# A change to a kernel

A Trainium2 kernel in Tile for eight cores. Each change is traced through the code before it is run; then its result is given, and at the end why.

## The inputs

From the reference program:

~~~python
D_MODEL = 2048
BATCH = 1
SEQ = 256
DEPTH = 1
HEAD_DIM = 128
N_HEADS_TOTAL = D_MODEL // HEAD_DIM
NA_HEADS = N_HEADS_TOTAL // 2
GQA_HEADS = N_HEADS_TOTAL - NA_HEADS
GQA_KV_HEADS = max(1, GQA_HEADS // 4)
NA_WIDTH = NA_HEADS * HEAD_DIM
GQA_WIDTH = GQA_HEADS * HEAD_DIM
GQA_KV_WIDTH = GQA_KV_HEADS * HEAD_DIM
MIX_WIDTH = NA_WIDTH + GQA_WIDTH
IN_PROJ_WIDTH = 3 * NA_WIDTH + GQA_WIDTH + 2 * GQA_KV_WIDTH
GRID_W = 64
NA_KH_MAX = 8
NA_KW = 16
Q_BLOCK = 128
ROPE_THETA = 10000.0
D_FF = ((8 * D_MODEL // 3) + 255) // 256 * 256
CONV_W = 3
EPS = 1e-6
kernel_name = "hybrid_natten_gqa_convffn_encoder"
_drawn_inputs = setup_float32
def setup_float32(seed: int = 0) -> dict:
    key = jax.random.key(0)
    ks = jax.random.split(key, 16)
    f32 = jnp.float32
    def nrm(k, shape, scale):
        return jax.random.normal(k, shape, f32) * scale
    def gain(k, shape):
        return 1.0 + 0.02 * jax.random.normal(k, shape, f32)
    return {
        "x": jax.random.normal(ks[0], (BATCH, SEQ, D_MODEL), f32),
        "ln1_g": gain(ks[1], (DEPTH, D_MODEL)),
        "w_in": nrm(ks[2], (DEPTH, D_MODEL, IN_PROJ_WIDTH), D_MODEL ** -0.5),
        "na_rpb": nrm(ks[3], (DEPTH, NA_HEADS, 2 * NA_KH_MAX - 1, 2 * NA_KW - 1), 0.1),
        "q_norm_g": gain(ks[4], (DEPTH, HEAD_DIM)),
        "k_norm_g": gain(ks[5], (DEPTH, HEAD_DIM)),
        "na_out_g": gain(ks[6], (DEPTH, NA_WIDTH)),
        "gqa_out_g": gain(ks[7], (DEPTH, GQA_WIDTH)),
        "w_out": nrm(ks[8], (DEPTH, MIX_WIDTH, D_MODEL), MIX_WIDTH ** -0.5),
        "ln2_g": gain(ks[9], (DEPTH, D_MODEL)),
        "w_up": nrm(ks[10], (DEPTH, D_MODEL, 2 * D_FF), D_MODEL ** -0.5),
        "conv_w": nrm(ks[11], (DEPTH, CONV_W, 2 * D_FF), CONV_W ** -0.5),
        "conv_b": nrm(ks[12], (DEPTH, 2 * D_FF), 0.02),
        "w_down": nrm(ks[13], (DEPTH, D_FF, D_MODEL), D_FF ** -0.5),
        "final_g": gain(ks[14], (D_MODEL,)),
    }
def setup_float32(seed=0):
    import zlib
    import numpy as np
    out = dict(_drawn_inputs(seed))
    spreads = {}
    factors = {'q_norm_g': 5.338,
     'k_norm_g': 4.671,
     'na_out_g': 5.085,
     'gqa_out_g': 5.213,
     'ln2_g': 4.785,
     'conv_b': 5.165,
     'final_g': 2.792}
    for name, (base, spread) in spreads.items():
        noise = np.random.default_rng([zlib.crc32(name.encode()), seed]).standard_normal(out[name].shape)
        drawn = base * np.exp(spread * noise) if base else spread * noise
        out[name] = __import__('jax').numpy.asarray(drawn.astype(out[name].dtype))
    for name, factor in factors.items():
        out[name] = (out[name] * factor).astype(out[name].dtype)
    return out
def setup_inputs():
    return {k: jnp.asarray(v).astype(jnp.bfloat16) for k, v in setup_float32(0).items()}
~~~

## The kernel

This version passes the check below.

~~~python
import numpy as np
import ml_dtypes
from concourse import bass, mybir
from concourse.libnrt import PhysicalAddress, get_dma_mask_from_physical, logical_to_physical_core_id
AF = mybir.ActivationFunctionType
ALU = mybir.AluOpType
AX = mybir.AxisListType
BF = mybir.dt.bfloat16
FH = mybir.dt.float16
F32 = mybir.dt.float32
ET = mybir.EngineType
ALL8 = ("core_a", "core_b", "hbm")
COL8 = ("hbm", "core_a", "core_b")
D = 2048
EPS = 1e-6
SC = float(128 ** -0.5)
def input_shard_spec():
    return {
        "x": (None, None, "hbm"),
        "ln1_g": (None, "hbm"),
        "w_in": (None, "hbm", None),
        "na_rpb": (None, ALL8, None, None),
        "na_out_g": (None, ALL8),
        "gqa_out_g": (None, ALL8),
        "w_out": (None, None, COL8),
        "ln2_g": (None, COL8),
        "w_down": (None, None, COL8),
        "final_g": (COL8,),
    }
def _tables():
    t = np.arange(256)
    row, col = (t // 64).astype(np.float32), (t % 64).astype(np.float32)
    inv = 1.0 / (np.float32(10000.0) ** (np.arange(0, 64, 2, dtype=np.float32) / 64))
    ang = np.concatenate([row[:, None] * inv[None], col[:, None] * inv[None]], -1)
    cos, sin = np.cos(ang), np.sin(ang)
    cs = np.stack([cos, sin], 1).reshape(2, 128, 2, 64).transpose(1, 0, 2, 3).reshape(128, 256)
    c = np.arange(64)
    st = np.clip(c - 8, 0, 48)
    inside = (c[None] >= st[:, None]) & (c[None] < st[:, None] + 16)
    mask = np.where(inside, 0.0, -1.0).astype(np.float32)
    mask = np.concatenate([mask[::-1], mask[::-1]], 0)
    flip = np.kron(np.eye(2), np.eye(64)[::-1])
    return [np.ascontiguousarray(a.astype(np.float16)) for a in (cs, np.concatenate([mask, flip], 1))]
def kernel(tc, ins, outs):
    nc = tc.nc
    out = outs[0]
    PE, DV, AC, GP, SP = nc.tensor, nc.vector, nc.scalar, nc.gpsimd, nc.sync
    ident_d = nc.inline_tensor(np.eye(128, dtype=ml_dtypes.bfloat16), name="ident_c")
    tab_d, tab2_d = [nc.inline_tensor(a, name=f"tab_c{i}") for i, a in enumerate(_tables())]
    scr = nc.dram_tensor("rpb_scr", [15, 128], BF)
    with (
        tc.sbuf_pool(name="sb", bufs=1) as sb,
        tc.sbuf_pool(name="wk", bufs=2) as wk,
        tc.psum_pool(name="ps", bufs=1) as ps,
    ):
        def T(shape, dt, name, tag=None):
            return sb.tile(shape, dt, name=name, tag=tag or name)
        def acc(shape, dt=F32, bufs=5):
            return ps.tile(shape, dt, name="acc", tag="acc", bufs=bufs)
        def tpt(shape, dt=BF):
            return ps.tile(shape, dt, name="tp", tag="tp", bufs=2)
        ctx = tc.manual_schedule(engines={ET.PE, ET.Activation, ET.DVE, ET.Pool})
        ctx.__enter__()
        wz = T([128, 256], BF, "wz")
        DV.memset(wz[:], 0.0)
        wm = ps.tile([128, 256], F32, name="wm", tag="wm", bufs=1)
        def warm(n):
            for _ in range(n):
                PE.matmul(wm[:], wz[:, 0:128], wz[:], start=True, stop=True)
        warm(18)
        xf = T([128, 2, 1024], BF, "xf")
        xv = ins["x"][0].rearrange("(t p) c -> p t c", p=128)
        ident = T([128, 128], BF, "ident")
        GP.dma_start(out=ident[:], in_=ident_d[:])
        tv = T([12, 128], BF, "tv")
        GP.dma_start(out=tv[0:8, :], in_=ins["ln1_g"][0].rearrange("(k p) -> k p", p=128))
        for e, t in ((SP, 0), (AC, 1)):
            e.dma_start(out=xf[:, t], in_=xv[:, t])
        AC.preload_act_table_set("natural_log_exp_and_others")
        pid = nc.sync.partition_id()
        pid_a = nc.scalar.partition_id()
        pid_v = nc.vector.partition_id()
        eps = T([128, 1], F32, "eps")
        DV.memset(eps[:], EPS)
        ones_b = T([128, 1], BF, "ones_b")
        DV.memset(ones_b[:], 1.0 / 1024)
        ones_f = T([128, 128], F32, "ones_f")
        DV.memset(ones_f[:], 1.0)
        win = T([128, 8, 1280], BF, "win", "big")
        wi = ins["w_in"][0].rearrange("(k p) c -> p k c", p=128)
        pr = pid // 2
        kv = pid // 4
        CH = ((0, 3), (3, 3), (6, 2))
        def load_in(c, w, ks, src):
            SP.dma_start(out=win[:, ks, c:c + w], in_=wi[:, ks, bass.ds(src, w)])
        tab = T([128, 256], FH, "tab")
        tab2 = T([128, 192], FH, "tab2")
        for k0, kn in CH:
            ks = slice(k0, k0 + kn)
            load_in(1024, 256, ks, pr * 256 + 3072)
            for i in range(2):
                load_in(768 + i * 128, 128, ks, kv * 128 + 4096 + i * 256)
        for i in range(2):
            for k0, kn in CH:
                load_in(i * 256, 256, slice(k0, k0 + kn), pr * 256 + i * 1024)
            if i == 0:
                SP.dma_start(out=tab[:], in_=tab_d[:])
        rp = T([15, 128], BF, "rp")
        GP.memset(rp[:], 0.0)
        GP.dma_start(out=rp[:, 48:79], in_=ins["na_rpb"][0, 0])
        GP.dma_start(out=tv[8:10, :], in_=ins["ln2_g"][0].rearrange("(k p) -> k p", p=128))
        GP.dma_start(out=tv[10:11, :], in_=ins["na_out_g"][:, :])
        GP.dma_start(out=tv[11:12, :], in_=ins["gqa_out_g"][:, :])
        identf = T([128, 128], F32, "identf")
        GP.tensor_copy(identf[:], ident[:])
        gqk = T([128, 2, 128], BF, "gqk")
        braw = T([128, 2, 4, 64], BF, "braw")
        identh = T([128, 128], FH, "identh")
        flip = T([128, 128], BF, "flip")
        mask = T([128, 64], F32, "mask")
        bias = T([128, 2, 4, 64], BF, "bias")
        gqf = T([128, 2, 128], F32, "gqf")
        gqn = T([128, 2, 128], F32, "gqn")
        Ct = T([128, 2, 2, 128], FH, "Ct")
        St = T([128, 2, 2, 128], FH, "St")
        def tables0():
            GP.dma_start(out=scr[:, :], in_=rp[:])
            GP.dma_start(out=gqk[:, 0, :], in_=ins["q_norm_g"][0:1, :].broadcast_to([128, 128]))
            GP.dma_start(out=gqk[:, 1, :], in_=ins["k_norm_g"][0:1, :].broadcast_to([128, 128]))
            GP.tensor_copy(identh[:], ident[:])
            GP.tensor_scalar(out=gqf[:, 0], in0=gqk[:, 0], scalar1=SC, scalar2=None, op0=ALU.mult)
            GP.tensor_copy(gqf[:, 1], gqk[:, 1])
        def bloads():
            SP.dma_start(out=tab2[:], in_=tab2_d[:])
            for qb in range(2):
                for r in range(2):
                    src = bass.AP(tensor=scr, offset=(7 - 2 * qb - r) * 128, ap=[[1, 64], [128, 4], [1, 64]])
                    SP.dma_start(out=braw[64 * r:64 * r + 64, qb], in_=src)
        def tables():
            cst = tab[:].rearrange("p (t a c) -> p t a c", t=2, a=2)
            gv_ = gqf[:].rearrange("p q (i two) -> p q i two", two=2)
            gn_ = gqn[:].rearrange("p q (i two) -> p q i two", two=2)
            GP.tensor_scalar(out=gqn[:], in0=gqf[:], scalar1=-1.0, scalar2=None, op0=ALU.mult)
            for t in range(2):
                sv = St[:, t].rearrange("p q (i two) -> p q i two", two=2)
                cv = Ct[:, t].rearrange("p q (i two) -> p q i two", two=2)
                for e in range(2):
                    GP.tensor_tensor(out=cv[:, :, :, e], in0=cst[:, t, 0].unsqueeze(1).broadcast_to([128, 2, 64]), in1=gv_[:, :, :, e], op=ALU.mult)
                    GP.tensor_tensor(out=sv[:, :, :, e], in0=cst[:, t, 1].unsqueeze(1).broadcast_to([128, 2, 64]), in1=(gv_ if e else gn_)[:, :, :, 1 - e], op=ALU.mult)
        def btables():
            GP.tensor_copy(flip[:], tab2[:, 64:192])
            GP.tensor_scalar(out=mask[:], in0=tab2[:, 0:64], scalar1=1e30, scalar2=None, op0=ALU.mult)
            GP.tensor_tensor(out=bias[:].rearrange("p a b c -> p (a b) c"), in0=braw[:].rearrange("p a b c -> p (a b) c"),
                             in1=mask[:].unsqueeze(1).broadcast_to([128, 8, 64]), op=ALU.add)
        wout = T([128, 16, 256], BF, "wout")
        wo = ins["w_out"][0].rearrange("(k p) c -> p k c", p=128)
        wup = T([128, 16, 1408], BF, "wup")
        wtl = T([128, 16, 128], BF, "wtl")
        wu = ins["w_up"][0].rearrange("(k p) c -> p k c", p=128)
        cw = T([8, 704], BF, "cw")
        cwi, cbi = ins["conv_w"][0], ins["conv_b"]
        fg = T([128, 256], BF, "fg")
        small = []
        for h in range(2):
            small.append((cw[h * 4:h * 4 + 3, :], cwi[:, bass.ds(pid * 704 + h * 5632, 704)]))
            small.append((cw[h * 4 + 3:h * 4 + 4, :], cbi[0:1, bass.ds(pid * 704 + h * 5632, 704)]))
        def load_up(part, pairs):
            c0, cn = ((0, 384), (384, 320))[part]
            for k2 in pairs:
                for h in range(2):
                    SP.dma_start(out=wup[:, 2 * k2:2 * k2 + 2, h * 704 + c0:h * 704 + c0 + cn], in_=wu[:, 2 * k2:2 * k2 + 2, bass.ds(pid * 704 + h * 5632 + c0, cn)])
        rs = T([128, 2], F32, "rs")
        rqk = T([128, 2, 256], FH, "rqk")
        rgg = T([128, 2, 384], FH, "rgg")
        rvv = T([128, 2, 128], FH, "rvv")
        e_na = T([128, 8, 256], FH, "e_na")
        e_gq = T([128, 2, 8, 128], FH, "e_gq")
        e_sn = T([128, 8, 2], F32, "e_sn")
        e_sg = T([128, 8, 2], F32, "e_sg")
        e_x = T([128, 2, 2, 8, 128], BF, "e_x")
        e_s2 = T([128, 8, 2], F32, "e_s2")
        e_gv = [T([128, 8, 256], BF, f"e_gv{j}") for j in range(6)]
        e_o = [T([128, 8, 256], BF, f"e_o{t}") for t in range(2)]
        e_s3 = [T([128, 8, 1], F32, f"e_s3{t}") for t in range(2)]
        gv = [T([128, 256], BF, f"gv{j}") for j in range(6)]
        G8 = [list(range(8))]
        shared = [gv[5], rs, rqk, rgg, rvv, e_na, e_gq, e_sn, e_sg, e_x, e_s2, *e_gv, *e_o, *e_s3]
        with tc.collective(replica_groups=G8, sems=25, shared_outs=[t[:] for t in shared]) as cc:
            sems = list(cc.sems)
            def bcast(dst, src, s, pat="R p f -> S p R f"):
                return cc.remote_dma_broadcast_einops(dst, src, remote_sem=s, repeat=pat)
            def psend(dst, src):
                s = sems.pop(0)
                for arm in tc.SwitchCoreId([ET.Pool], n=128):
                    p = logical_to_physical_core_id(arm.logical ^ 1, 0, trn_type="TRN2")
                    pa = PhysicalAddress.from_phys(p)
                    cc.remote_dma(dst, src, remote_sem=s, pid=pa.pnc, routing_id=pa.rid,
                                  dma_engine_mask=get_dma_mask_from_physical(arm.pa.phys, p))
                cc.wait_inc(s, 16, acquire=[dst])
            def rstd(dst, mean):
                AC.activation(out=dst, in_=mean, func=AF.Ln, bias=eps[:])
                AC.activation(out=dst, in_=dst, func=AF.Exp, scale=-0.5)
            vec = T([128, 12], F32, "vec")
            tvp = tpt([128, 12])
            PE.transpose(tvp[:, 0:8], tv[0:8, :], ident[0:8, 0:8])
            DV.tensor_copy(vec[:, 0:8], tvp[:, 0:8])
            hT = T([128, 8, 256], FH, "hT")
            ssq1 = T([128, 2], F32, "ssq1")
            junk = T([128, 2, 1024], BF, "junk")
            for t in range(2):
                AC.activation(out=junk[:, t], in_=xf[:, t], func=AF.Square, scale=D ** -0.5, accum_out=ssq1[:, t:t + 1])
            psend(rs[:], ssq1[:])
            tables0()
            bloads()
            tables()
            def htrans(k2):
                tp = tpt([128, 2, 256])
                for kk in range(2):
                    k = 2 * k2 + kk
                    for t in range(2):
                        PE.transpose(tp[:, kk, t * 128:(t + 1) * 128], xf[:, t, k * 128:(k + 1) * 128], ident[:])
                for kk in range(2):
                    k = 2 * k2 + kk
                    if kk and k2 > 1:
                        AC.activation(out=hT[:, k], in_=tp[:, kk], func=AF.Copy, scale=vec[:, k:k + 1])
                    else:
                        DV.tensor_scalar(out=hT[:, k], in0=tp[:, kk], scalar1=vec[:, k:k + 1], scalar2=None, op0=ALU.mult)
            G = [acc([128, 512]) for _ in range(2)]
            Qa, Ka, VN = [acc([128, 2, 256]) for _ in range(3)]
            def proj_g(ks, ts=(0, 1)):
                for k in ks:
                    for t in ts:
                        PE.matmul(G[t][:], hT[:, k, t * 128:(t + 1) * 128], win[:, k, 768:1280], start=k == 0, stop=k == 7)
            def proj_v(ks):
                for k in ks:
                    for t in range(2):
                        PE.matmul(VN[:, t], hT[:, k, t * 128:(t + 1) * 128], win[:, k, 512:768], start=k == 0 and t == 0, stop=k == 7 and t == 1)
            def proj_qk(i, ks):
                A = (Qa, Ka)[i]
                for k in ks:
                    for hh in range(2):
                        c0 = i * 256 + hh * 128
                        PE.matmul(A[:, hh], win[:, k, c0:c0 + 128], hT[:, k], start=k == 0 and hh == 0, stop=k == 7 and hh == 1)
            htrans(0)
            warm(1)
            htrans(1)
            warm(1)
            proj_g(range(3))
            htrans(2)
            warm(1)
            htrans(3)
            ssa = T([128, 2], F32, "ssa")
            DV.tensor_tensor(out=ssa[:], in0=rs[:], in1=ssq1[:], op=ALU.add)
            r1 = T([128, 2], F32, "r1")
            rstd(r1[:], ssa[:])
            def rowcast(r, name):
                dg = T([128, 2, 128], F32, name + "d", "dg")
                for t in range(2):
                    DV.tensor_scalar(out=dg[:, t], in0=identf[:], scalar1=r[:, t:t + 1], scalar2=None, op0=ALU.mult)
                rbp = tpt([128, 256], F32)
                PE.matmul(rbp[:], ones_f[:], dg[:].rearrange("p t f -> p (t f)"), start=True, stop=True)
                rb = T([128, 256], F32, name)
                DV.tensor_copy(rb[:], rbp[:])
                return rb
            proj_g(range(3, 6))
            tvp = tpt([128, 12])
            PE.transpose(tvp[:], tv[:], ident[0:12, 0:12])
            vec2 = T([128, 12], F32, "vec2")
            DV.tensor_copy(vec2[:], tvp[:])
            for t in range(2):
                proj_g(range(6, 8), (t,))
            s_g = T([128, 2, 3, 128], FH, "s_g")
            o_g = T([128, 2, 128], FH, "o_g")
            s_v = T([128, 2, 128], FH, "s_v")
            o_v = T([128, 2, 128], FH, "o_v")
            o_qk = T([128, 2, 256], FH, "o_qk")
            s_qk = T([128, 2, 256], FH, "s_qk")
            ha, hv = pid_a % 2, pid_v % 2
            def evac(t, o, i):
                if t == 0:
                    AC.activation(out=o, in_=i, func=AF.Copy, scale=r1[:, 0:1])
                else:
                    DV.tensor_scalar(out=o, in0=i, scalar1=r1[:, 1:2], scalar2=None, op0=ALU.mult)
            for t in range(2):
                evac(t, s_g[:, t, 0:2].rearrange("p a c -> p (a c)"), G[t][:, 0:256])
                evac(t, s_g[:, t, 2], G[t][:, bass.ds((1 - (ha, hv)[t]) * 128 + 256, 128)])
            psend(rgg[:], s_g[:].rearrange("p t a c -> p t (a c)"))
            for t in range(2):
                evac(t, o_g[:, t], G[t][:, bass.ds((ha, hv)[t] * 128 + 256, 128)])
            DV.tensor_copy(win[:, 0:8:4, 512], s_g[:, :, 2, 0])
            for k0 in (0, 4):
                load_in(512, 256, slice(k0, k0 + 4), pr * 256 + 2048)
            DV.tensor_copy(wout[:, 0:16:2, 0], s_g[:, 1, 2, 0:8])
            for k0 in (8, 10, 12, 14, 0, 2, 4, 6):
                SP.dma_start(out=wout[:, k0:k0 + 2], in_=wo[:, k0:k0 + 2])
            xo = T([128, 2, 256], BF, "xo")
            DV.tensor_copy(xo[:, :, 0], s_g[:, :, 2, 0])
            SP.dma_start(out=xo[:], in_=xv[:, :, bass.ds(pr * 256, 256)])
            for o, i in small:
                SP.dma_start(out=o, in_=i)
            proj_qk(0, range(4))
            r1b = rowcast(r1, "r1b")
            proj_qk(0, range(4, 8))
            proj_qk(1, range(8))
            qk_flat = [A[:].rearrange("p h c -> p (h c)") for A in (Qa, Ka)]
            def part_qk(i):
                DV.scalar_tensor_tensor(out=s_qk[:, i], in0=qk_flat[i][:, bass.ds((1 - hv) * 256, 256)], scalar=SC if i == 0 else 1.0, in1=r1b[:], op0=ALU.mult, op1=ALU.mult)
            def own_qk(i):
                DV.scalar_tensor_tensor(out=o_qk[:, i], in0=qk_flat[i][:, bass.ds(hv * 256, 256)], scalar=SC if i == 0 else 1.0, in1=r1b[:], op0=ALU.mult, op1=ALU.mult)
            def send_v():
                for t in range(2):
                    AC.activation(out=s_v[:, t], in_=VN[:, t, bass.ds((1 - ha) * 128, 128)], func=AF.Copy, scale=r1[:, t:t + 1])
                psend(rvv[:], s_v[:])
                for t in range(2):
                    AC.activation(out=o_v[:, t], in_=VN[:, t, bass.ds(ha * 128, 128)], func=AF.Copy, scale=r1[:, t:t + 1])
                DV.tensor_copy(wup[:, 0, 0:1408:704], s_v[:, 1, 0:2])
                load_up(0, range(3))
            rg4 = rgg[:].rearrange("p t (a c) -> p t a c", a=3)
            xg = T([128, 2, 2, 128], FH, "xg")
            vs = T([128, 2, 2, 128], FH, "vs")
            sq_j = T([128, 128], BF, "sq_j")
            ssg = T([128, 2, 2], F32, "ssg")
            rg = T([128, 2, 2], F32, "rg")
            m1 = T([128, 2, 2, 128], FH, "m1")
            m2 = T([128, 2, 2, 128], FH, "m2")
            gr = T([128, 2, 2, 128], FH, "gr")
            grk = T([128, 2, 128], FH, "grk")
            qkT = [T([128, 2, 256], FH, f"qkT{g}") for g in range(2)]
            e_a, e_sa = (e_na, e_gq), (e_sn, e_sg)
            nm = [[T([128, 1], F32, f"nm{g}{qb}") for qb in range(2)] for g in range(2)]
            sm = [[T([128, 1], F32, f"sm{g}{qb}") for qb in range(2)] for g in range(2)]
            P = [[T([128, 256], FH, f"P{g}{qb}") for qb in range(2)] for g in range(2)]
            PT = [[T([128, 256], FH, f"PT{g}{kb}") for kb in range(2)] for g in range(2)]
            S = [[None] * 2 for g in range(2)]
            O = [None] * 2
            om = [T([128, 256], FH, f"om{g}") for g in range(2)]
            ssl = [T([128, 2], F32, f"ssl{g}") for g in range(2)]
            s1 = [sems.pop(0) for _ in range(3)]
            def gtrans(q):
                tp = tpt([128, 256], FH)
                for t in range(2):
                    PE.transpose(tp[:, t * 128:(t + 1) * 128], (grk[:, t] if q else gr[:, t, 0]), identh[:])
                return tp
            def scores(g):
                for qb in range(2):
                    S[g][qb] = acc([128, 256])
                    PE.matmul(S[g][qb][:], qkT[g][:, 0, qb * 128:(qb + 1) * 128], qkT[g][:, 1], start=True, stop=g == 1)
                    if g == 0:
                        PE.matmul(S[g][qb][:], flip[:], bias[:, qb].rearrange("p a b -> p (a b)"), start=False, stop=True)
            def smax(g, qb):
                DV.tensor_reduce(out=nm[g][qb][:], in_=S[g][qb][:], axis=AX.X, op=ALU.max, negate=True)
                if g:
                    DV.tensor_tensor(out=nm[g][qb][:], in0=nm[g][qb][:], in1=rg[:, 0, qb:qb + 1], op=ALU.mult)
            def sexp(g, qb):
                AC.activation(out=P[g][qb][:], in_=S[g][qb][:], func=AF.Exp, bias=nm[g][qb][:], scale=rg[:, 0, qb:qb + 1] if g else 1.0, accum_out=sm[g][qb][:])
            def snorm(g):
                for qb in range(2):
                    DV.reciprocal(out=sm[g][qb][:], in_=sm[g][qb][:])
                for qb in range(2):
                    DV.tensor_scalar(out=P[g][qb][:], in0=P[g][qb][:], scalar1=sm[g][qb][:], scalar2=None, op0=ALU.mult)
            def ptrans(g):
                for kb in range(2):
                    pt = tpt([128, 256], FH)
                    for qb in range(2):
                        PE.transpose(pt[:, qb * 128:(qb + 1) * 128], P[g][qb][:, kb * 128:(kb + 1) * 128], identh[:])
                    if kb:
                        AC.activation(out=PT[g][kb][:], in_=pt[:], func=AF.Copy)
                    else:
                        DV.tensor_copy(PT[g][kb][:], pt[:])
            def pv(g):
                O[g] = acc([128, 256])
                for kb in range(2):
                    PE.matmul(O[g][:], vs[:, g, kb], PT[g][kb][:], start=kb == 0, stop=kb == 1)
            def osend(g):
                if g:
                    for t in range(2):
                        DV.tensor_scalar(out=om[1][:, t * 128:(t + 1) * 128], in0=O[1][:, t * 128:(t + 1) * 128], scalar1=vec2[:, 11:12], scalar2=None, op0=ALU.mult)
                        cc.wait_inc(s1[t], bcast(e_gq[:, t], om[1][:, t * 128:(t + 1) * 128], s1[t]), acquire=[e_gq[:, t]])
                else:
                    DV.tensor_scalar(out=om[0][:], in0=O[0][:], scalar1=vec2[:, 10:11], scalar2=None, op0=ALU.mult)
                    cc.wait_inc(s1[2], bcast(e_na[:], om[0][:], s1[2]), acquire=[e_na[:]])
            def ossq(g):
                sq = T([128, 256], BF, f"sq{g}")
                AC.activation(out=sq[:], in_=O[g][:], func=AF.Square)
                return sq
            def ssend(g, sq):
                ssp = acc([128, 2])
                for t in range(2):
                    PE.matmul(ssp[:, t:t + 1], sq[:, t * 128:(t + 1) * 128], ones_b[:], start=True, stop=True)
                AC.activation(out=ssl[g][:], in_=ssp[:], func=AF.Copy)
                ss = sems.pop(0)
                cc.wait_inc(ss, bcast(e_sa[g][:], ssl[g][:], ss), acquire=[e_sa[g][:]])
            part_qk(0)
            DV.tensor_tensor(out=xg[:, :, 1], in0=s_g[:, :, 0], in1=rg4[:, :, 0], op=ALU.add)
            DV.tensor_tensor(out=xg[:, :, 0], in0=o_g[:], in1=rg4[:, :, 2], op=ALU.add)
            for q in (1, 0):
                for t in range(2):
                    AC.activation(out=sq_j[:], in_=xg[:, t, q], func=AF.Square, scale=SC, accum_out=ssg[:, q, t:t + 1])
                rstd(rg[:, q], ssg[:, q])
            xgp = xg[:].rearrange("p a b (i two) -> p (a b) i two", two=2)
            stp = St[:].rearrange("p a b (i two) -> p (a b) i two", two=2)
            m2p = m2[:].rearrange("p a b (i two) -> p (a b) i two", two=2)
            GP.tensor_tensor(out=m2p[:, :, :, 1], in0=xgp[:, :, :, 0], in1=stp[:, :, :, 1], op=ALU.mult)
            DV.tensor_tensor(out=m1[:], in0=xg[:], in1=Ct[:], op=ALU.mult)
            DV.tensor_tensor(out=m2p[:, :, :, 0], in0=xgp[:, :, :, 1], in1=stp[:, :, :, 0], op=ALU.mult)
            DV.tensor_tensor(out=gr[:], in0=m1[:], in1=m2[:], op=ALU.add)
            for t in range(2):
                DV.tensor_scalar(out=grk[:, t], in0=gr[:, t, 1], scalar1=rg[:, 1, t:t + 1], scalar2=None, op0=ALU.mult)
            GP.tensor_tensor(out=vs[:, 1], in0=s_g[:, :, 1], in1=rg4[:, :, 1], op=ALU.add)
            part_qk(1)
            psend(rqk[:], s_qk[:])
            btables()
            own_qk(0)
            own_qk(1)
            for q in (1, 0):
                tq = gtrans(q)
                AC.activation(out=qkT[1][:, q], in_=tq[:], func=AF.Copy)
            proj_v(range(4))
            scores(1)
            proj_v(range(4, 8))
            for qb in range(2):
                DV.tensor_reduce(out=nm[1][qb][:], in_=S[1][qb][:], axis=AX.X, op=ALU.max, negate=True)
            for qb in range(2):
                DV.tensor_tensor(out=nm[1][qb][:], in0=nm[1][qb][:], in1=rg[:, 0, qb:qb + 1], op=ALU.mult)
            send_v()
            DV.tensor_tensor(out=qkT[0][:], in0=o_qk[:], in1=rqk[:], op=ALU.add)
            for qb in range(2):
                sexp(1, qb)
            warm(4)
            scores(0)
            snorm(1)
            smax(0, 0)
            sexp(0, 0)
            smax(0, 1)
            sexp(0, 1)
            DV.tensor_tensor(out=vs[:, 0], in0=o_v[:], in1=rvv[:], op=ALU.add)
            ptrans(1)
            warm(2)
            pv(1)
            snorm(0)
            osend(1)
            ptrans(0)
            warm(2)
            pv(0)
            q1 = ossq(1)
            osend(0)
            DV.tensor_copy(wup[:, 6:14, 0:1408:704], om[0][:, 0:16].rearrange("p (k h) -> p k h", h=2))
            load_up(0, range(3, 7))
            q0 = ossq(0)
            ssend(1, q1)
            warm(6)
            ssend(0, q0)
            ro = [T([128, 2], F32, f"ro{g}") for g in range(2)]
            def orstd(g):
                sst = T([128, 2], F32, f"sst{g}")
                DV.tensor_reduce(out=sst[:], in_=e_sa[g][:].rearrange("p r f -> p f r"), axis=AX.X, op=ALU.add)
                rstd(ro[g][:], sst[:])
            xm = T([128, 2, 256], F32, "xm")
            s2l = T([128, 2], F32, "s2l")
            Pn = [acc([128, 256]) for _ in range(2)]
            Pg = [acc([128, 256]) for _ in range(2)]
            t1 = [T([128, 256], F32, f"t1{t}") for t in range(2)]
            orstd(1)
            orstd(0)
            for t in range(2):
                for k in range(8):
                    PE.matmul(Pg[t][:], e_gq[:, t, k], wout[:, 8 + k], start=k == 0, stop=k == 7)
                DV.scalar_tensor_tensor(out=t1[t][:], in0=Pg[t][:], scalar=ro[1][:, t:t + 1], in1=xo[:, t], op0=ALU.mult, op1=ALU.add)
            sx = [[sems.pop(0) for _ in range(2)] for _ in range(2)]
            xmb = [T([128, 256], BF, f"xmb{t}") for t in range(2)]
            xT = [T([128, 2, 128], BF, f"xT{t}") for t in range(2)]
            def outg(t, ks):
                for k in ks:
                    PE.matmul(Pn[t][:], e_na[:, k, t * 128:(t + 1) * 128], wout[:, k], start=k == 0, stop=k == 7)
            def send_x(t):
                for c in range(2):
                    tp = tpt([128, 128])
                    PE.transpose(tp[:], xmb[t][:, c * 128:(c + 1) * 128], ident[:])
                    if c == 0:
                        AC.activation(out=xT[t][:, 0], in_=tp[:], func=AF.Copy, scale=vec2[:, 8:9])
                    else:
                        DV.tensor_scalar(out=xT[t][:, 1], in0=tp[:], scalar1=vec2[:, 9:10], scalar2=None, op0=ALU.mult)
                    cc.wait_inc(sx[t][c], bcast(e_x[:, t, c], xT[t][:, c], sx[t][c]), acquire=[e_x[:, t, c]])
            outg(0, range(8))
            outg(1, range(5))
            for t in range(2):
                DV.scalar_tensor_tensor(out=xmb[t][:], in0=Pn[t][:], scalar=ro[0][:, t:t + 1], in1=t1[t][:], op0=ALU.mult, op1=ALU.add)
                if t == 0:
                    send_x(0)
                    outg(1, range(5, 8))
            warm(3)
            send_x(1)
            for h in range(2):
                GP.tensor_copy(wup[:, 14:16, h * 704], xT[1][:, h, 0:2])
            load_up(0, (7,))
            load_up(1, range(8))
            wdn = T([128, 8, 6, 256], BF, "wdn", "big")
            GP.tensor_copy(wdn[:, :, :, 0].rearrange("p r j -> p (r j)"), xT[1][:].rearrange("p c f -> p (c f)")[:, 0:48])
            wd = ins["w_down"][0].rearrange("(r c) n -> c r n", c=704)
            for j in range(5):
                for r in range(0, 8, 2):
                    SP.dma_start(out=wdn[:, r:r + 2, j, :], in_=wd[j * 128:(j + 1) * 128, r:r + 2])
            SP.dma_start(out=fg[:], in_=ins["final_g"][:].unsqueeze(0).broadcast_to([128, 256]))
            for h in range(2):
                SP.dma_start(out=wdn[h * 64:h * 64 + 64, 0:4, 5, :], in_=wd[640:704, h::2])
            for t in range(2):
                DV.scalar_tensor_tensor(out=xm[:, t], in0=Pn[t][:], scalar=ro[0][:, t:t + 1], in1=t1[t][:], op0=ALU.mult, op1=ALU.add)
                AC.activation(out=junk[:, t, 0:256], in_=xm[:, t], func=AF.Square, scale=D ** -0.5, accum_out=s2l[:, t:t + 1])
            xlo = [T([128, 256], BF, f"xlo{t}") for t in range(2)]
            ss2 = sems.pop(0)
            cc.wait_inc(ss2, bcast(e_s2[:], s2l[:], ss2), acquire=[e_s2[:]])
            for t in range(2):
                DV.tensor_tensor(out=xlo[t][:], in0=xm[:, t], in1=xmb[t][:], op=ALU.subtract)
            for ks in (slice(0, 10), slice(10, 16)):
                for h in range(2):
                    GP.tensor_copy(wtl[:, ks, h * 64:h * 64 + 64], wup[:, ks, h * 704 + 640:h * 704 + 704])
            cwp = tpt([128, 7, 8])
            for j in range(5):
                PE.transpose(cwp[:, j], cw[:, j * 128:(j + 1) * 128], ident[0:8, 0:8])
            PE.transpose(cwp[0:64, 5], cw[:, 640:704], ident[0:8, 0:8])
            PE.transpose(cwp[:, 6], cw[:, 576:704], ident[0:8, 0:8])
            cvw = T([128, 6, 8], F32, "cvw")
            DV.tensor_copy(cvw[:, 0:5], cwp[:, 0:5])
            DV.tensor_copy(cvw[0:64, 5, 0:4], cwp[0:64, 5, 0:4])
            DV.tensor_copy(cvw[64:128, 5, 0:4], cwp[64:128, 6, 4:8])
            warm(8)
            s2 = T([128, 2], F32, "s2")
            DV.tensor_reduce(out=s2[:], in_=e_s2[:].rearrange("p r f -> p f r"), axis=AX.X, op=ALU.add)
            r2 = T([128, 2], F32, "r2")
            rstd(r2[:], s2[:])
            AC.preload_act_table_set("silu_and_others")
            tg = [[T([128, 258], BF, f"tg{i}{h}") for h in range(2)] for i in range(2)]
            for z in tg[0] + tg[1]:
                DV.memset(z[:], 0.0)
            def up(js, ks):
                for k in ks:
                    q = k // 2
                    for j in js:
                        for h in range(2 if j < 5 else 1):
                            l = wup[:, k, h * 704 + j * 128:h * 704 + (j + 1) * 128] if j < 5 else wtl[:, k]
                            PE.matmul(U[j][:, h], l, e_x[:, :, k % 2, (q % 4) * 2 + q // 4], start=k == 0 and h == 0, stop=k == 15 and (h == 1 or j == 5))
            zy = [None] * 6
            def conv_a(j):
                nh = 2 if j < 5 else 1
                z = tg[{5: 0, 4: 1}.get(j, j % 2)]
                y = [wk.tile([128, 256], BF, name=f"y{h}") for h in range(nh)]
                w = [[cvw[:, j, h * 4 + q:h * 4 + q + 1] for q in range(4)] for h in range(nh)]
                for h in range(nh):
                    DV.tensor_tensor(out=z[h][:, 1:257], in0=U[j][:, h], in1=r2b[:], op=ALU.mult)
                    AC.activation(out=y[h][:], in_=z[h][:, 1:257], func=AF.Identity, scale=w[h][1], bias=w[h][3])
                zy[j] = (z, y, w)
            def conv_b(j):
                nh = 2 if j < 5 else 1
                z, y, w = zy[j]
                x0 = [wk.tile([128, 256], BF, name=f"x{h}") for h in range(nh)]
                for h in range(nh):
                    AC.activation(out=x0[h][:], in_=z[h][:, 0:256], func=AF.Copy, scale=w[h][0])
                    DV.scalar_tensor_tensor(out=y[h][:], in0=z[h][:, 2:258], scalar=w[h][2], in1=y[h][:], op0=ALU.mult, op1=ALU.add)
                for h in range(nh):
                    DV.tensor_tensor(out=y[h][:], in0=y[h][:], in1=x0[h][:], op=ALU.add)
                s = wk.tile([128, 256], BF, name="s")
                if j < 5:
                    AC.activation(out=s[:], in_=y[0][:], func=AF.Silu)
                    DV.tensor_tensor(out=gv[j][:], in0=s[:], in1=y[1][:], op=ALU.mult)
                else:
                    AC.activation(out=s[64:128], in_=y[0][0:64], func=AF.Silu)
                    DV.tensor_tensor(out=g5o[64:128], in0=s[64:128], in1=y[0][64:128], op=ALU.mult)
                    psend(gv[5][0:64], g5o[64:128])
                    GP.tensor_copy(gv[5][64:128], g5o[64:128])
                sj = sems.pop(0)
                cc.wait_inc(sj, bcast(e_gv[j][:], gv[j][:], sj), acquire=[e_gv[j][:]])
            g5o = T([128, 256], BF, "g5o")
            U = [None] * 6
            NH = 14
            for i, j in enumerate((0, 1, 2, 3, 5, 4)):
                U[j] = acc([128, 2, 256])
                if j == 0:
                    for t in range(2):
                        for k in [*range(0, NH, 2), *range(1, NH, 2)]:
                            q = k // 2
                            for h in range(2):
                                PE.matmul(U[j][:, h, t * 128:(t + 1) * 128], wup[:, k, h * 704 + j * 128:h * 704 + (j + 1) * 128], e_x[:, t, k % 2, (q % 4) * 2 + q // 4], start=k == 0 and h == 0 and t == 0, stop=False)
                    up((j,), range(NH, 16))
                    r2b = rowcast(r2, "r2b")
                else:
                    up((j,), range(16))
                conv_a(j)
                conv_b(j)
            AC.preload_act_table_set("natural_log_exp_and_others")
            Dp = [acc([128, 256]) for _ in range(2)]
            def down(t, js, stop=False):
                for j in js:
                    for r in range(8 if j < 5 else 4):
                        rr = r if j < 5 else 2 * r + 1
                        PE.matmul(Dp[t][:], e_gv[j][:, rr, t * 128:(t + 1) * 128], wdn[:, r, j], start=False, stop=stop and j == js[-1] and r == (7 if j < 5 else 3))
            for t in range(2):
                PE.matmul(Dp[t][:], ident[:], xmb[t][:], start=True, stop=False)
                PE.matmul(Dp[t][:], ident[:], xlo[t][:], start=False, stop=False)
            down(0, (0, 1, 2, 3, 5))
            down(1, (0, 1))
            down(0, (4,), True)
            down(1, (2, 3, 5, 4), True)
            og = [T([128, 256], BF, f"og{t}") for t in range(2)]
            r3 = [T([128, 1], F32, f"r3{t}") for t in range(2)]
            for t in range(2):
                s3l = T([128, 1], F32, f"s3l{t}")
                DV.tensor_tensor(out=og[t][:], in0=Dp[t][:], in1=fg[:], op=ALU.mult)
                AC.activation(out=junk[:, t, 256:512], in_=Dp[t][:], func=AF.Square, scale=D ** -0.5, accum_out=s3l[:])
                ss = sems.pop(0)
                cc.wait_inc(ss, bcast(e_s3[t][:], s3l[:], ss), acquire=[e_s3[t][:]])
                ss = sems.pop(0)
                cc.wait_inc(ss, bcast(e_o[t][:], og[t][:], ss), acquire=[e_o[t][:]])
                if t == 0:
                    s3 = T([128, 1], F32, f"s3{t}")
                    DV.tensor_reduce(out=s3[:], in_=e_s3[t][:].rearrange("p r f -> p f r"), axis=AX.X, op=ALU.add)
                    rstd(r3[t][:], s3[:])
            for t in range(2):
                if t == 1:
                    s3 = T([128, 1], F32, f"s3{t}")
                    DV.tensor_reduce(out=s3[:], in_=e_s3[t][:].rearrange("p r f -> p f r"), axis=AX.X, op=ALU.add)
                    rstd(r3[t][:], s3[:])
                of = [T([128, 4, 256], BF, f"of{t}{h}", (("hT", "xf"), ("m1", "m2"))[t][h]) for h in range(2)]
                src = e_o[t][:].rearrange("p (q h) f -> p h q f", h=2)
                DV.tensor_scalar(out=of[0][:], in0=src[:, 0], scalar1=r3[t][:], scalar2=None, op0=ALU.mult)
                AC.activation(out=of[1][:, 2:4], in_=src[:, 1, 2:4], func=AF.Copy, scale=r3[t][:])
                DV.tensor_scalar(out=of[1][:, 0:2], in0=src[:, 1, 0:2], scalar1=r3[t][:], scalar2=None, op0=ALU.mult)
                for h in range(2):
                    SP.dma_start(out=out[0, t * 128:(t + 1) * 128, h * 1024:(h + 1) * 1024], in_=of[h][:].rearrange("p q f -> p (q f)"))
        ctx.__exit__(None, None, None)
~~~

## The check

Each version is built for the chip and then run in the instruction-level simulator with its race detector on. The run must end, and the outputs must be finite and agree with the reference within bounds. A version can fail by a data race, a semaphore race, a deadlock, NaN or inf, wrong values, a read of memory that it has not written, or a refusal by the build. The simulator fills memory that was never written with NaN and refuses most reads of bytes that still belong to an earlier tile. Tile gives a tile its slot at its first write; tiles of one tag take their slots in the order in which the code first writes them, while other ready work may be reordered; a deadlock over slots is found when the kernel is built.

## Change 1, to the kernel above

~~~diff
--- before.py
+++ after.py
@@ -33,7 +33,7 @@
     inv = 1.0 / (np.float32(10000.0) ** (np.arange(0, 64, 2, dtype=np.float32) / 64))
     ang = np.concatenate([row[:, None] * inv[None], col[:, None] * inv[None]], -1)
     cos, sin = np.cos(ang), np.sin(ang)
-    cs = np.stack([cos, sin], 1).reshape(2, 128, 2, 64).transpose(1, 0, 2, 3).reshape(128, 256)
+    cs = np.stack([cos, sin, -sin], 1).reshape(2, 128, 3, 64).transpose(1, 0, 2, 3).reshape(128, 384)
     c = np.arange(64)
     st = np.clip(c - 8, 0, 48)
     inside = (c[None] >= st[:, None]) & (c[None] < st[:, None] + 16)
@@ -67,7 +67,7 @@
         def warm(n):
             for _ in range(n):
                 PE.matmul(wm[:], wz[:, 0:128], wz[:], start=True, stop=True)
-        warm(18)
+        warm(15)
         xf = T([128, 2, 1024], BF, "xf")
         xv = ins["x"][0].rearrange("(t p) c -> p t c", p=128)
         ident = T([128, 128], BF, "ident")
@@ -86,6 +86,8 @@
         DV.memset(ones_b[:], 1.0 / 1024)
         ones_f = T([128, 128], F32, "ones_f")
         DV.memset(ones_f[:], 1.0)
+        lsc = T([128, 1], F32, "lsc")
+        DV.memset(lsc[:], float(np.log(SC)))
         win = T([128, 8, 1280], BF, "win", "big")
         wi = ins["w_in"][0].rearrange("(k p) c -> p k c", p=128)
         pr = pid // 2
@@ -93,60 +95,59 @@
         CH = ((0, 3), (3, 3), (6, 2))
         def load_in(c, w, ks, src):
             SP.dma_start(out=win[:, ks, c:c + w], in_=wi[:, ks, bass.ds(src, w)])
-        tab = T([128, 256], FH, "tab")
+        tab = T([128, 384], FH, "tab")
         tab2 = T([128, 192], FH, "tab2")
         for k0, kn in CH:
             ks = slice(k0, k0 + kn)
             load_in(1024, 256, ks, pr * 256 + 3072)
             for i in range(2):
                 load_in(768 + i * 128, 128, ks, kv * 128 + 4096 + i * 256)
+            if k0 == 3:
+                SP.dma_start(out=tab[:], in_=tab_d[:])
         for i in range(2):
             for k0, kn in CH:
                 load_in(i * 256, 256, slice(k0, k0 + kn), pr * 256 + i * 1024)
-            if i == 0:
-                SP.dma_start(out=tab[:], in_=tab_d[:])
+        gq1 = T([1, 256], BF, "gq1")
+        GP.dma_start(out=gq1[:, 0:128], in_=ins["q_norm_g"][0:1, :])
+        GP.dma_start(out=gq1[:, 128:256], in_=ins["k_norm_g"][0:1, :])
+        ones_r = T([1, 128], BF, "ones_r")
+        DV.memset(ones_r[:], 1.0)
         rp = T([15, 128], BF, "rp")
-        GP.memset(rp[:], 0.0)
-        GP.dma_start(out=rp[:, 48:79], in_=ins["na_rpb"][0, 0])
-        GP.dma_start(out=tv[8:10, :], in_=ins["ln2_g"][0].rearrange("(k p) -> k p", p=128))
-        GP.dma_start(out=tv[10:11, :], in_=ins["na_out_g"][:, :])
-        GP.dma_start(out=tv[11:12, :], in_=ins["gqa_out_g"][:, :])
         identf = T([128, 128], F32, "identf")
-        GP.tensor_copy(identf[:], ident[:])
-        gqk = T([128, 2, 128], BF, "gqk")
         braw = T([128, 2, 4, 64], BF, "braw")
         identh = T([128, 128], FH, "identh")
         flip = T([128, 128], BF, "flip")
         mask = T([128, 64], F32, "mask")
         bias = T([128, 2, 4, 64], BF, "bias")
-        gqf = T([128, 2, 128], F32, "gqf")
-        gqn = T([128, 2, 128], F32, "gqn")
+        gqf = T([128, 2, 128], BF, "gqf")
         Ct = T([128, 2, 2, 128], FH, "Ct")
         St = T([128, 2, 2, 128], FH, "St")
-        def tables0():
-            GP.dma_start(out=scr[:, :], in_=rp[:])
-            GP.dma_start(out=gqk[:, 0, :], in_=ins["q_norm_g"][0:1, :].broadcast_to([128, 128]))
-            GP.dma_start(out=gqk[:, 1, :], in_=ins["k_norm_g"][0:1, :].broadcast_to([128, 128]))
-            GP.tensor_copy(identh[:], ident[:])
-            GP.tensor_scalar(out=gqf[:, 0], in0=gqk[:, 0], scalar1=SC, scalar2=None, op0=ALU.mult)
-            GP.tensor_copy(gqf[:, 1], gqk[:, 1])
-        def bloads():
+        def gloads():
+            GP.memset(rp[:], 0.0)
+            GP.dma_start(out=rp[:, 48:79], in_=ins["na_rpb"][0, 0])
+            GP.dma_start(out=tv[8:10, :], in_=ins["ln2_g"][0].rearrange("(k p) -> k p", p=128))
+            GP.dma_start(out=tv[10:11, :], in_=ins["na_out_g"][:, :])
+            GP.dma_start(out=tv[11:12, :], in_=ins["gqa_out_g"][:, :])
+        def bloads(gate):
+            DV.tensor_copy(tab2[:, 0:1], gate)
+            DV.tensor_copy(braw[:, :, :, 0], gate.unsqueeze(2).broadcast_to([128, 2, 4]))
             SP.dma_start(out=tab2[:], in_=tab2_d[:])
             for qb in range(2):
                 for r in range(2):
                     src = bass.AP(tensor=scr, offset=(7 - 2 * qb - r) * 128, ap=[[1, 64], [128, 4], [1, 64]])
                     SP.dma_start(out=braw[64 * r:64 * r + 64, qb], in_=src)
-        def tables():
-            cst = tab[:].rearrange("p (t a c) -> p t a c", t=2, a=2)
-            gv_ = gqf[:].rearrange("p q (i two) -> p q i two", two=2)
-            gn_ = gqn[:].rearrange("p q (i two) -> p q i two", two=2)
-            GP.tensor_scalar(out=gqn[:], in0=gqf[:], scalar1=-1.0, scalar2=None, op0=ALU.mult)
-            for t in range(2):
-                sv = St[:, t].rearrange("p q (i two) -> p q i two", two=2)
+        cst = tab[:].rearrange("p (t a c) -> p t a c", t=2, a=3)
+        gv_ = gqf[:].rearrange("p q (i two) -> p q i two", two=2)
+        def ctable():
+            for t in range(2):
                 cv = Ct[:, t].rearrange("p q (i two) -> p q i two", two=2)
                 for e in range(2):
                     GP.tensor_tensor(out=cv[:, :, :, e], in0=cst[:, t, 0].unsqueeze(1).broadcast_to([128, 2, 64]), in1=gv_[:, :, :, e], op=ALU.mult)
-                    GP.tensor_tensor(out=sv[:, :, :, e], in0=cst[:, t, 1].unsqueeze(1).broadcast_to([128, 2, 64]), in1=(gv_ if e else gn_)[:, :, :, 1 - e], op=ALU.mult)
+        def stable():
+            for t in range(2):
+                sv = St[:, t].rearrange("p q (i two) -> p q i two", two=2)
+                for e in range(2):
+                    DV.tensor_tensor(out=sv[:, :, :, e], in0=cst[:, t, 2 - e].unsqueeze(1).broadcast_to([128, 2, 64]), in1=gv_[:, :, :, 1 - e], op=ALU.mult)
         def btables():
             GP.tensor_copy(flip[:], tab2[:, 64:192])
             GP.tensor_scalar(out=mask[:], in0=tab2[:, 0:64], scalar1=1e30, scalar2=None, op0=ALU.mult)
@@ -209,10 +210,12 @@
             junk = T([128, 2, 1024], BF, "junk")
             for t in range(2):
                 AC.activation(out=junk[:, t], in_=xf[:, t], func=AF.Square, scale=D ** -0.5, accum_out=ssq1[:, t:t + 1])
+            GP.tensor_copy(identf[:], ident[:])
+            GP.tensor_copy(identh[:], ident[:])
             psend(rs[:], ssq1[:])
-            tables0()
-            bloads()
-            tables()
+            gloads()
+            GP.dma_start(out=scr[:, :], in_=rp[:])
+            ctable()
             def htrans(k2):
                 tp = tpt([128, 2, 256])
                 for kk in range(2):
@@ -221,12 +224,13 @@
                         PE.transpose(tp[:, kk, t * 128:(t + 1) * 128], xf[:, t, k * 128:(k + 1) * 128], ident[:])
                 for kk in range(2):
                     k = 2 * k2 + kk
-                    if kk and k2 > 1:
+                    if k2 % 2:
                         AC.activation(out=hT[:, k], in_=tp[:, kk], func=AF.Copy, scale=vec[:, k:k + 1])
                     else:
                         DV.tensor_scalar(out=hT[:, k], in0=tp[:, kk], scalar1=vec[:, k:k + 1], scalar2=None, op0=ALU.mult)
+            gps = acc([128, 256])
             G = [acc([128, 512]) for _ in range(2)]
-            Qa, Ka, VN = [acc([128, 2, 256]) for _ in range(3)]
+            Qa, Ka = [acc([128, 2, 256]) for _ in range(2)]
             def proj_g(ks, ts=(0, 1)):
                 for k in ks:
                     for t in ts:
@@ -242,33 +246,44 @@
                         c0 = i * 256 + hh * 128
                         PE.matmul(A[:, hh], win[:, k, c0:c0 + 128], hT[:, k], start=k == 0 and hh == 0, stop=k == 7 and hh == 1)
             htrans(0)
-            warm(1)
             htrans(1)
             warm(1)
-            proj_g(range(3))
+            proj_g((0,))
+            PE.matmul(gps[:], ones_r[:], gq1[:], start=True, stop=True)
             htrans(2)
-            warm(1)
+            AC.activation(out=gqf[:].rearrange("p a c -> p (a c)"), in_=gps[:], func=AF.Copy)
+            proj_g((1,))
+            VN = acc([128, 2, 256])
             htrans(3)
+            proj_g((2, 3))
             ssa = T([128, 2], F32, "ssa")
             DV.tensor_tensor(out=ssa[:], in0=rs[:], in1=ssq1[:], op=ALU.add)
             r1 = T([128, 2], F32, "r1")
             rstd(r1[:], ssa[:])
-            def rowcast(r, name):
+            def rowdiag(r, name):
                 dg = T([128, 2, 128], F32, name + "d", "dg")
                 for t in range(2):
                     DV.tensor_scalar(out=dg[:, t], in0=identf[:], scalar1=r[:, t:t + 1], scalar2=None, op0=ALU.mult)
+                return dg
+            def rowmm(dg):
                 rbp = tpt([128, 256], F32)
                 PE.matmul(rbp[:], ones_f[:], dg[:].rearrange("p t f -> p (t f)"), start=True, stop=True)
+                return rbp
+            def rowcast(r, name):
+                rbp = rowmm(rowdiag(r, name))
                 rb = T([128, 256], F32, name)
                 DV.tensor_copy(rb[:], rbp[:])
                 return rb
-            proj_g(range(3, 6))
+            stable()
+            proj_g(range(4, 6))
             tvp = tpt([128, 12])
             PE.transpose(tvp[:], tv[:], ident[0:12, 0:12])
             vec2 = T([128, 12], F32, "vec2")
             DV.tensor_copy(vec2[:], tvp[:])
+            r1d = rowdiag(r1, "r1b")
             for t in range(2):
                 proj_g(range(6, 8), (t,))
+            r1p = rowmm(r1d)
             s_g = T([128, 2, 3, 128], FH, "s_g")
             o_g = T([128, 2, 128], FH, "o_g")
             s_v = T([128, 2, 128], FH, "s_v")
@@ -290,17 +305,18 @@
             DV.tensor_copy(win[:, 0:8:4, 512], s_g[:, :, 2, 0])
             for k0 in (0, 4):
                 load_in(512, 256, slice(k0, k0 + 4), pr * 256 + 2048)
+            bloads(s_g[:, 1, 2, 0:1])
             DV.tensor_copy(wout[:, 0:16:2, 0], s_g[:, 1, 2, 0:8])
             for k0 in (8, 10, 12, 14, 0, 2, 4, 6):
                 SP.dma_start(out=wout[:, k0:k0 + 2], in_=wo[:, k0:k0 + 2])
             xo = T([128, 2, 256], BF, "xo")
             DV.tensor_copy(xo[:, :, 0], s_g[:, :, 2, 0])
+            r1b = T([128, 256], F32, "r1b")
+            DV.tensor_copy(r1b[:], r1p[:])
             SP.dma_start(out=xo[:], in_=xv[:, :, bass.ds(pr * 256, 256)])
             for o, i in small:
                 SP.dma_start(out=o, in_=i)
-            proj_qk(0, range(4))
-            r1b = rowcast(r1, "r1b")
-            proj_qk(0, range(4, 8))
+            proj_qk(0, range(8))
             proj_qk(1, range(8))
             qk_flat = [A[:].rearrange("p h c -> p (h c)") for A in (Qa, Ka)]
             def part_qk(i):
@@ -311,10 +327,11 @@
                 for t in range(2):
                     AC.activation(out=s_v[:, t], in_=VN[:, t, bass.ds((1 - ha) * 128, 128)], func=AF.Copy, scale=r1[:, t:t + 1])
                 psend(rvv[:], s_v[:])
+                DV.tensor_copy(wup[:, 0, 0:1408:704], s_v[:, 1, 0:2])
+                load_up(0, range(3))
+            def own_v():
                 for t in range(2):
                     AC.activation(out=o_v[:, t], in_=VN[:, t, bass.ds(ha * 128, 128)], func=AF.Copy, scale=r1[:, t:t + 1])
-                DV.tensor_copy(wup[:, 0, 0:1408:704], s_v[:, 1, 0:2])
-                load_up(0, range(3))
             rg4 = rgg[:].rearrange("p t (a c) -> p t a c", a=3)
             xg = T([128, 2, 2, 128], FH, "xg")
             vs = T([128, 2, 2, 128], FH, "vs")
@@ -356,7 +373,6 @@
             def snorm(g):
                 for qb in range(2):
                     DV.reciprocal(out=sm[g][qb][:], in_=sm[g][qb][:])
-                for qb in range(2):
                     DV.tensor_scalar(out=P[g][qb][:], in0=P[g][qb][:], scalar1=sm[g][qb][:], scalar2=None, op0=ALU.mult)
             def ptrans(g):
                 for kb in range(2):
@@ -390,13 +406,16 @@
                 AC.activation(out=ssl[g][:], in_=ssp[:], func=AF.Copy)
                 ss = sems.pop(0)
                 cc.wait_inc(ss, bcast(e_sa[g][:], ssl[g][:], ss), acquire=[e_sa[g][:]])
-            part_qk(0)
             DV.tensor_tensor(out=xg[:, :, 1], in0=s_g[:, :, 0], in1=rg4[:, :, 0], op=ALU.add)
             DV.tensor_tensor(out=xg[:, :, 0], in0=o_g[:], in1=rg4[:, :, 2], op=ALU.add)
             for q in (1, 0):
                 for t in range(2):
                     AC.activation(out=sq_j[:], in_=xg[:, t, q], func=AF.Square, scale=SC, accum_out=ssg[:, q, t:t + 1])
-                rstd(rg[:, q], ssg[:, q])
+                AC.activation(out=rg[:, q], in_=ssg[:, q], func=AF.Ln, bias=eps[:])
+                if q:
+                    AC.activation(out=rg[:, q], in_=rg[:, q], func=AF.Exp, scale=-0.5)
+                else:
+                    AC.activation(out=rg[:, q], in_=rg[:, q], func=AF.Exp, scale=-0.5, bias=lsc[:])
             xgp = xg[:].rearrange("p a b (i two) -> p (a b) i two", two=2)
             stp = St[:].rearrange("p a b (i two) -> p (a b) i two", two=2)
             m2p = m2[:].rearrange("p a b (i two) -> p (a b) i two", two=2)
@@ -407,6 +426,7 @@
             for t in range(2):
                 DV.tensor_scalar(out=grk[:, t], in0=gr[:, t, 1], scalar1=rg[:, 1, t:t + 1], scalar2=None, op0=ALU.mult)
             GP.tensor_tensor(out=vs[:, 1], in0=s_g[:, :, 1], in1=rg4[:, :, 1], op=ALU.add)
+            part_qk(0)
             part_qk(1)
             psend(rqk[:], s_qk[:])
             btables()
@@ -422,22 +442,24 @@
                 DV.tensor_reduce(out=nm[1][qb][:], in_=S[1][qb][:], axis=AX.X, op=ALU.max, negate=True)
             for qb in range(2):
                 DV.tensor_tensor(out=nm[1][qb][:], in0=nm[1][qb][:], in1=rg[:, 0, qb:qb + 1], op=ALU.mult)
+            sexp(1, 0)
             send_v()
+            sexp(1, 1)
+            own_v()
             DV.tensor_tensor(out=qkT[0][:], in0=o_qk[:], in1=rqk[:], op=ALU.add)
-            for qb in range(2):
-                sexp(1, qb)
             warm(4)
             scores(0)
+            warm(6)
             snorm(1)
             smax(0, 0)
             sexp(0, 0)
             smax(0, 1)
             sexp(0, 1)
-            DV.tensor_tensor(out=vs[:, 0], in0=o_v[:], in1=rvv[:], op=ALU.add)
             ptrans(1)
             warm(2)
             pv(1)
             snorm(0)
+            GP.tensor_tensor(out=vs[:, 0], in0=o_v[:], in1=rvv[:], op=ALU.add)
             osend(1)
             ptrans(0)
             warm(2)
~~~

### Trace

1. Inventory in diff order.
 - `_tables`: `cs` becomes cos, sin, -sin, 384 columns.
 - `warm(18)` becomes `warm(15)`: bank `wm` only.
 - `lsc` [128,1] F32 is new, set by DV.
 - `tab` grows to 384 columns and its DMA moves to k0 == 3. `gq1` [1,256] and `ones_r` [1,128] are new, while `gqk` and `gqn` go. `gqf` becomes BF without SC. `tables0` goes, `tables` splits into `ctable` (Pool) and `stable` (DV), and `gloads` is a new helper. `bloads` takes a gate.
 - `identf`/`identh` copies move before `psend(rs[:], ...)`. After it come `gloads()`, the `scr` store and `ctable()`.
 - htrans: the engine split alters. `gps` joins tag `acc` (5 slots), and the VN tile() call moves later.
 - The htrans/proj_g interleave alters: a K=1 matmul into `gps`, an ACT copy to `gqf`, `stable()`, and rowcast split into rowdiag/rowmm (tag `tp`, 2 slots).
 - `bloads(s_g[:, 1, 2, 0:1])` and the `r1b` copy move.
 - send_v loses o_v to `own_v`; snorm loops merge; rg for q gets bias `lsc`; part_qk(0) moves; sexp(1, ·) is interleaved; vs[:, 0] moves to Pool.

2. Table layout. The stack has shape (256,3,64), then (2,128,3,64), transposed to (128,2,3,64), which is 384 columns. `tab` viewed with t=2, a=3 gives c=64. In `stable`, e=0 takes index 2 (-sin) times gain element 1; e=1 takes index 1 (sin) times gain element 0. The old code gave sin times `gn_` element 1 (negated) and sin times `gv_` element 0. The values agree.

3. SC. `gqf[:, 0]` formerly carried SC, which is gone. The loop `for q in (1, 0)` takes the plain Exp for q=1 (k) and `bias=lsc[:]` for q=0, so rg[:, 0] = exp(-0.5 ln + ln SC) = SC·rstd. It enters nm[1] as a multiplier and `sexp` as `scale=rg[:, 0, qb:qb + 1]`, so the score argument is the same product. The fp16 `gr` for q grows by about 11, to tens, well inside fp16. `lsc` is written by DV memset before use.

4. Who writes `gqf` before its first read? Formerly `tables0()` wrote it on Pool (`GP.tensor_scalar(out=gqf[:, 0], ...)` and `GP.tensor_copy(gqf[:, 1], gqk[:, 1])`) and `tables()` came after. Both writers are deleted. The only remaining writer is `AC.activation(out=gqf[:].rearrange("p a c -> p (a c)"), in_=gps[:], func=AF.Copy)`, which stands after `htrans(2)`.

 The readers are `ctable` and `stable`, through `gv_`. In issue order the code runs `psend(rs[:], ssq1[:])`, `gloads()`, `GP.dma_start(out=scr[:, :], in_=rp[:])`, `ctable()`, then the definition of htrans, the tile() calls, `htrans(0)`, `htrans(1)`, `warm(1)`, `proj_g((0,))`, the `gps` matmul, `htrans(2)`, and the ACT copy.

 `def ctable()` only defines, but the call `ctable()` is a real one at that point. Its first trip is t=0, e=0: `GP.tensor_tensor(out=cv[:, :, :, 0], in0=cos, in1=gv_[:, :, :, 0])`, reading 128 elements of `gqf` per partition. Its last is t=1, e=1. All four are traced before any write of `gqf`.

5. Could the dependency be recovered later? Dependencies come from the access history as instructions are traced, so a read traced before the write gets no RAW edge on it. The later ACT write receives a WAR edge instead and waits for the four Pool reads. Pool is also in the `manual_schedule` set. So on every schedule the read comes before the write.

 `gqf` has its own tag, bufs 1, and a tile takes its slot at its first write, so at the read it has no written bytes and no slot. The read is of memory never written. `gv_` as a mere view made early is harmless; the Pool read is not. `stable()`, called after the ACT copy, is in order, so only the cosine table is hit. Had the read been let through, `Ct` would be NaN and `m1` with it.

6. PSUM acc slots. First writes run G0, G1 (`proj_g((0,))`), gps, Qa, Ka, VN, then S[1][0] and S[1][1]. VN is the sixth with five slots. gps is released after the ACT copy and the G tiles after the `s_g`/`o_g` evacuation, both issued before `proj_v(range(4))` and needing nothing from VN. No cycle appears. Banks remain 5 + 2 + 1 = 8.

7. tp slots. `r1p` is held from `rowmm(r1d)` until `DV.tensor_copy(r1b[:], r1p[:])`. The next tp tile comes in `gtrans(1)`, well after that copy. Two slots suffice.

8. The `gps` matmul: `ones_r` is K=1, M=128 and `gq1` is N=256, both at partition 0 in BF, with an fp32 output of 1 KiB in one bank and start=True. That is legal; `gq1` is filled by two Pool DMAs and `ones_r` by DV before it.

9. `tv` rows 8 to 11 now load in `gloads`, after `psend`. The first transpose reads `tv[0:8, :]` only, and the full `PE.transpose(tvp[:], tv[:], ...)` is traced after `gloads()`. It closes. `scr` is stored before `bloads` reads it, and `rp` has its memset and DMA before the store.

10. `bloads` gate: [128,1] unsqueezed and broadcast to [128,2,4] matches `braw[:, :, :, 0]`; the DMAs overwrite it afterwards. `btables()` comes later in the code.

11. V path: `own_v` reads VN before `GP.tensor_tensor(out=vs[:, 0], ...)`, which precedes `pv(0)`. All its operands are SBUF, so Pool is allowed to touch them; the Trainium skill's PSUM page bars it only from PSUM.

12. Weighing. Steps 2, 3 and 6 to 11 leave nothing standing. Step 4 is certain and early on every core: Pool multiplies by `gqf` before its sole writer is traced. The forecast is a read of unwritten memory; NaN in `Ct` is the second form that the same fault could take.

Verdict before the run: it reads memory that it has not written, or goes out of bounds (chance of passing: 3 in 100).

### Result

The version read memory that it had not written, or went out of bounds.

~~~text
concourse.bass_interp.WorkerFailure: Worker process crashed during simulation: 7 (exit code 1)
Worker 7 raised RuntimeError: Attempt to read data for sbuf tensor gqf_176 (id: 26) accessed memory that's uninitialized
~~~

## Trying a fix

Steps 4 and 5 found this fault: worker 7's uninitialized read of `gqf_176` is `ctable()` reading `gqf` before its only writer. The repair has to trace those Pool reads after the ACT copy from `gps`; moving the call there keeps the new gain path and Pool's order.

~~~diff
--- before.py
+++ after.py
@@ -216,5 +216,4 @@
             gloads()
             GP.dma_start(out=scr[:, :], in_=rp[:])
-            ctable()
             def htrans(k2):
                 tp = tpt([128, 2, 256])
@@ -253,4 +252,5 @@
             htrans(2)
             AC.activation(out=gqf[:].rearrange("p a c -> p (a c)"), in_=gps[:], func=AF.Copy)
+            ctable()
             proj_g((1,))
             VN = acc([128, 2, 256])
~~~

All four cosine products now follow the write of `gqf` and wait for it, as `stable()` does. No Pool instruction stands between the old and new place, so Pool's order is unchanged, and the `gps` matmul needs only `gq1` and `ones_r`, so no cycle arises. No tile or count is added. What remains is a second fault in this large change that the early crash hid, such as a slot order or a rounding error; the traced steps give no sign of one. Chance of passing: 88 in 100.

The patched version passed the check.

The run confirms the cause: with the call behind the ACT copy the version passes (not run on a chip). The patch cures the fault, adds no needless order and keeps the whole change. Any later place ahead of the `m1` multiply would also order the reads. The forecast's "needs only `gq1` and `ones_r`" is too narrow: the `gps` matmul also takes an `acc` slot and stands behind `proj_g((0,))` on PE.

## Why change 1 failed

Tile draws dependencies from the order in which the code issues accesses, so a read traced before a write never waits for it, even through a view. Before the change, `tables0()` wrote both halves of `gqf` on Pool before `tables()` read them. On a chip `Ct` would be built from stale SBUF contents and spoil the GQA queries and keys.

The trace in hindsight. The forecast was right, and by the true cause: step 4, with step 5 ruling out a later rescue. Step 5's words "no slot" go too far: the version was built and ran as far as the read, and the message names an SBUF tensor with uninitialized memory, so the read had an address and lacked only written bytes. Step 6 holds: VN's first write is in `proj_v(range(4))`, after those of G0, G1, gps, Qa and Ka, and the slot that it needs is released by work that does not depend on VN. Step 7 holds too: no other `tpt` call is executed between `rowmm(r1d)` and `gtrans(1)`. The result settles that the read is refused rather than passed on as NaN, and its build had already settled the slot doubts; the patched version settles the gate and V-path doubts for the simulator only.

To carry over. When a change moves or replaces the write that a tile's readers rely on, on the same engine or another, compare that line with every call that reads the tile, views made earlier included: a helper called before the writer gets no dependency on it.
